# A change to a kernel

A Trainium2 kernel in raw Bass for eight cores. Each change is traced through the code before it is run; then its result is given, and at the end why.

## The inputs

From the reference program:

~~~python
D_MODEL = 1024
BATCH = 4
SEQ = 4096
DEPTH = 1
CTX_LEN = 256
GRID_W = 64
HG_HEADS = 8
HG_HEAD_DIM = 128
HG_WIDTH = HG_HEADS * HG_HEAD_DIM
CONV_WIDTH = 1024
CONV_K = 3
MIX_WIDTH = HG_WIDTH + CONV_WIDTH
HG_COLS = 5 * HG_WIDTH
CONV_COLS = 4 * CONV_WIDTH
IN_COLS = HG_COLS + CONV_COLS
CHUNK = 64
EPS = 1e-6
def setup_inputs(seed: int = 0) -> dict:
    key = jax.random.key(seed)
    ks = jax.random.split(key, 13)
    f32 = jnp.float32
    x = jax.random.normal(ks[0], (BATCH, SEQ, D_MODEL), f32)
    c = jax.random.normal(ks[1], (BATCH, D_MODEL), f32)
    ctx = jax.random.normal(ks[2], (BATCH, CTX_LEN, D_MODEL), f32)
    c_ctx = jax.random.normal(ks[3], (D_MODEL,), f32)
    norm_w = 1.0 + 0.02 * jax.random.normal(ks[4], (DEPTH, D_MODEL), f32)
    w_ada = 0.5 * D_MODEL ** -0.5 * jax.random.normal(ks[5], (DEPTH, D_MODEL, 3 * D_MODEL), f32)
    b_ada = 0.02 * jax.random.normal(ks[6], (DEPTH, 3 * D_MODEL), f32)
    w_in = D_MODEL ** -0.5 * jax.random.normal(ks[7], (DEPTH, D_MODEL, IN_COLS), f32)
    hg_lb_logits = 0.1 * jax.random.normal(ks[8], (2, DEPTH + 1, HG_WIDTH), f32)
    hg_onorm_w = 1.0 + 0.02 * jax.random.normal(ks[9], (DEPTH, HG_HEAD_DIM), f32)
    conv_w = CONV_K ** -0.5 * jax.random.normal(ks[10], (DEPTH, CONV_K, CONV_WIDTH), f32)
    w_out = MIX_WIDTH ** -0.5 * jax.random.normal(ks[11], (DEPTH, MIX_WIDTH, D_MODEL), f32)
    final_norm_w = 1.0 + 0.02 * jax.random.normal(ks[12], (D_MODEL,), f32)
    return {'x': x, 'c': c, 'ctx': ctx, 'c_ctx': c_ctx, 'norm_w': norm_w, 'w_ada': w_ada,
            'b_ada': b_ada, 'w_in': w_in, 'hg_lb_logits': hg_lb_logits, 'hg_onorm_w': hg_onorm_w,
            'conv_w': conv_w, 'w_out': w_out, 'final_norm_w': final_norm_w}
~~~

## The kernel

This version passes the check below. Parts that the changes do not touch are left out, as marked.

~~~python
import numpy as np
from contextlib import ExitStack
import concourse.bass as bass
import concourse.mybir as mybir
from concourse.bass_utils import run_bass_kernel_spmd
F32 = mybir.dt.float32
BF16 = mybir.dt.bfloat16
AF = mybir.ActivationFunctionType
ALU = mybir.AluOpType
EPS = 1e-6
class Cfg:
    def __init__(self, D=1024, NH=8, NCC=8, T_OWN=2048, T_PRE=2048, T_CTX=256, GRID_W=64):
        self.D, self.NH, self.NCC = D, NH, NCC
# ... lines 14 to 19 left out
def build(cfg):
    D, NH, NCC, KD, NM = cfg.D, cfg.NH, cfg.NCC, cfg.KD, cfg.NM
    T_OWN, T_PRE, T_CTX = cfg.T_OWN, cfg.T_PRE, cfg.T_CTX
    HALF, NHALF = cfg.HALF, cfg.NHALF
    NBO, NBP = T_OWN // 512, T_PRE // 512
    NCO, NCP, NCX = T_OWN // 128, T_PRE // 128, T_CTX // 128
# ... lines 26 to 40 left out
    wout_d = dt("w_out", [128, NM * D])
    fw_d = dt("fw_bc", [128, D])
    out_d = dt("out", [T_OWN, D], "ExternalOutput")
    pe, act, dve, pool, sp = nc.tensor, nc.scalar, nc.vector, nc.gpsimd, nc.sync
    with ExitStack() as es:
        names = """d_lbl d_misc d_fw d_c d_wada0 d_wada1 d_gb d_x0 d_x1 d_x2 d_x3 d_x4 d_x5 d_x6 d_x7
            d_wp0 d_wp1 d_wh0 d_wh1 d_wc0 d_wc1 d_wo0 d_wo1 d_wo2 d_wo3 d_xr0 d_xr1 d_xr2 d_out0 d_out1 d_out2
            g_const g_ones g_lf v_lb a_lb a_c v_c p_ada v_mod v_gate a_sq0 a_ln a_rstd v_xs p_xT a_ev v_ev
            p_z a_sg p_v v_v a_lf v_sc v_e1 a_e1 a_eb v_kh p_kT v_kt p_P v_S
# ... lines 50 to 62 stand in the diff
        modsb = sb(es, "modsb", [128, 2 * KD, 2]); gvec = sb(es, "gvec", [128, KD, 2])
        lbl = sb(es, "lbl", [128, 2, 2, NH]); lbd = sb(es, "lbd", [128, 2, NH])
        oml = sb(es, "oml", [128, 2, NH]); noml = sb(es, "noml", [128, 2, NH])
        onw = sb(es, "onw", [128, 1]); convw = sb(es, "convw", [128, 3, NCC])
        normw = sb(es, "normw", [128, KD]); badafm = sb(es, "badafm", [128, 2 * KD])
        ones_b = sb(es, "ones_b", [128, 128], BF16)
        pb = [es.enter_context(nc.psum_tensor(f"pb{i}", [128, 512], F32)) for i in range(8)]
# ... lines 70 to 84 left out
        for (xd, hT, TT, which, tbase) in segs:
# ... lines 86 to 95 left out
        def consts_pool(e):
            n = 0
            def step(inst):
                return inst.then_inc(S["g_const"], 1)
            step(e.memset(ident_f[:], 0.0))
            e.wait_ge(S["g_const"], 1)
            step(e.affine_select(out=ident_f[:], in_=ident_f[:], pattern=[[-1, 128]], compare_op=ALU.not_equal,
                                 fill=1.0, base=0, channel_multiplier=1))
            e.wait_ge(S["g_const"], 2)
            step(e.tensor_copy(out=ident_b[:], in_=ident_f[:]))
            step(e.memset(maskA, 1.0))
            step(e.memset(maskB, 1.0))
            step(e.memset(scanmask[:], 1.0))
            step(e.memset(ones_b[:], 1.0))
            e.wait_ge(S["g_const"], 7)
            step(e.affine_select(out=maskA, in_=maskA, pattern=[[1, 128]], compare_op=ALU.is_ge,
# ... lines 112 to 118 stand in the diff
            e.dma_start(out=convw[:].rearrange("p a b -> p (a b)"), in_=convw_d[:, :]).then_inc(S["d_misc"], 16)
            e.dma_start(out=normw[:], in_=normw_d[:, :]).then_inc(S["d_misc"], 16)
            e.dma_start(out=badafm[:], in_=badafm_d[:, :]).then_inc(S["d_misc"], 16)
# ... lines 122 to 132 left out
        def stageA_pe(e):
            e.wait_ge(S["v_c"], 2)
            for kind in range(2):
                e.wait_ge(S[f"d_wada{kind}"], 16)
                for jo in range(KD):
                    col = (kind * KD + jo) * 2
                    for ji in range(KD):
                        mm = e.matmul(pb[6][:, col:col + 2], lhsT=wada_sb[kind][:, ji, jo * 128:(jo + 1) * 128],
                                      rhs=sc2[:, ji, :], start=(ji == 0), stop=(ji == KD - 1))
                mm.then_inc(S["p_ada"], 1)
            e.wait_ge(S["d_wada0"], 32)
            for hf in range(NHALF):
                for ji in range(KD):
                    mm = e.matmul(pb[4 + hf][:, 0:HALF], lhsT=screp[:, ji, :], rhs=wada_sb[0][:, ji, hf * HALF:(hf + 1) * HALF],
                                  start=(ji == 0), stop=(ji == KD - 1))
                mm.then_inc(S["p_ada"], 1)
# ... lines 149 to 159 left out
        def stageA_act(e):
# ... lines 161 to 165 left out
            for gi, (xd, hT, which, xi0, t0, G) in enumerate(xgroups):
# ... lines 167 to 175 left out
                for j in range(0, KD, 2):
                    e.wait_ge(S["p_xT"], gi * KD + j + 1)
                    e.activation(out=hT_slice(hT, j, t0, G), in_=pb[0][:, 0:G * 128], func=AF.Identity,
                                 scale=gvec[:, j, which:which + 1], bias=modsb[:, j, which:which + 1]).then_inc(S["a_ev"], 1)
# ... lines 180 to 233 left out
        for hd in range(NH):
# ... lines 235 to 243 left out
        def stageB_pe(e):
            after_stageA(e)
            def state_part(gi, grp):
# ... lines 247 to 253 left out
                for bi, (hd, wg, hT, tok0, n, form, ld, si, vbuf, vt0, first, nv) in enumerate(grp):
# ... lines 255 to 260 left out
                    for i in range(nch):
                        mm = e.matmul(pb[5 + bi][:, 0:128], lhsT=ktokb[jj % 4][:, i, :], rhs=vbuf[:, vt0 + i, :],
                                      start=(i == 0), stop=(i == nch - 1))
                    mm.then_inc(S["p_P"], 1)
            for gi, grp in enumerate(all_groups):
                for bi, (hd, wg, hT, tok0, n, form, ld, si, vbuf, vt0, first, nv) in enumerate(grp):
# ... lines 267 to 271 left out
                    for j in range(KD):
                        mm = e.matmul(pb[jj % 4][:, 0:n], lhsT=wp[hd % 2][:, wg, j, :], rhs=hT[:, j, tok0:tok0 + n],
                                      start=(j == 0), stop=(j == KD - 1))
                    mm.then_inc(S["p_z"], 1)
                    if nv is not None:
                        if hd * NVJ + nv > 0:
                            e.wait_ge(S["v_v"], hd * NVJ + nv)
                        for i in range(n // 128):
                            for j in range(KD):
                                mm = e.matmul(pb[4][:, i * 128:(i + 1) * 128], lhsT=hT[:, j, tok0 + i * 128:tok0 + (i + 1) * 128],
# ... lines 282 to 286 left out
        def stageB_act(e):
            after_stageA(e)
            for gi, grp in enumerate(all_groups):
# ... lines 290 to 295 left out
                for bi, (hd, wg, hT, tok0, n, form, ld, si, vbuf, vt0, first, nv) in enumerate(grp):
# ... lines 297 to 300 left out
                    e.activation(out=lft[jj % 4][:, 1:n + 1], in_=sgt[jj % 4][:, 0:n], func=AF.Ln,
                                 scale=noml[:, ld, hd:hd + 1], bias=1.0).then_inc(S["a_lf"], 1)
# ... lines 303 to 313 left out
        def stageB_dve(e):
# ... lines 315 to 334 left out
            for gi, grp in enumerate(all_groups):
# ... lines 336 to 344 left out
                for bi, (hd, wg, hT, tok0, n, form, ld, si, vbuf, vt0, first, nv) in enumerate(grp):
# ... lines 346 to 350 left out
                    if form == "suf":
                        e.tensor_tensor_scan(out=bb[:, 0:n], data0=ones512[:, 0:n], data1=lf[:, 1:n + 1], initial=0.0,
                                             op0=ALU.mult, op1=ALU.add).then_inc(S["v_sc"], 1)
# ... lines 354 to 358 left out
                    else:
                        e.wait_ge(S["g_lf"], hd + 1)
                        e.tensor_tensor_scan(out=bb[:, 0:n], data0=lf[:, 0:n], data1=ones512[:, 0:n], initial=0.0,
                                             op0=ALU.add, op1=ALU.mult).then_inc(S["v_sc"], 1)
                for bi, (hd, wg, hT, tok0, n, form, ld, si, vbuf, vt0, first, nv) in enumerate(grp):
# ... lines 364 to 367 left out
                    e.scalar_tensor_tensor(out=khat[jj % 4][:, 0:n], in0=sgt[jj % 4][:, 0:n], scalar=oml[:, ld, hd:hd + 1],
                                           in1=bbt[jj % 4][:, 0:n], op0=ALU.mult, op1=ALU.mult).then_inc(S["v_kh"], 1)
# ... lines 370 to 392 left out
        U1 = NH * NBO
        ymixT = sb(es, "ymixT", [128, NM, T_OWN], BF16)
        wh = [sb(es, f"wh{i}", [128, 5 * KD * 128], BF16) for i in range(2)]
        wc = [sb(es, f"wc{i}", [128, 4 * KD * 128], BF16) for i in range(2)]
# ... lines 397 to 410 stand in the diff
        vh = sb(es, "vh", [128, NCO, 128], BF16)
        SpF = sb(es, "SpF", [128, NCO, 128], BF16); SpG = sb(es, "SpG", [128, 4, 128], BF16)
# ... lines 413 to 425 stand in the diff
            return 3 - t % 4 if (t // 4) % 2 else t % 4
        def dF(hd):
            return 0 if hd % 2 else 1
# ... lines 429 to 433 left out
        for s in range(NS):
            n, m, t = s, s - 1, s - 4
            kinds = []
            if s < NE:
                P1, CV = n < U1, 0 <= m < U1
# ... lines 439 to 450 left out
        def bank_of(kind, i):
            return PRJ[ring_at[(kind, i)] % 4]
# ... lines 453 to 458 left out
        wog = [wh[0][:, 0:4 * D]] + [hT_own[:, b, :, :].rearrange("p j t -> p (j t)") for b in range(3)]
        wo4 = [w.rearrange("p (m d) -> p m d", m=4) for w in wog]
        hT3 = hT_own[:, 3, :, :].rearrange("p j t -> p (j t)")
# ... lines 462 to 468 stand in the diff
        tiles = [4 * blk2(U1 - 4 + j) + i for j in range(4) for i in range(4)]
        MORD = list(range(NH - 1)) + list(range(NH, NM)) + [NH - 1]
        def stageC_pe(e):
            after_stageB(e)
            def proj(kind, i, w, b):
                bank = take_bank(e, kind, i)
                for j in range(KD):
                    mm = e.matmul(bank[:, :], lhsT=w[:, j, :], rhs=hT_own[:, b, j, :], start=(j == 0), stop=(j == KD - 1))
                mm.then_inc(S["p_" + kind], 1)
            def keysT(s, n, t):
                if s > 1:
                    e.wait_ge(S["a_kt"], s - 1)
                if t >= 0:
                    e.wait_ge(S["v_k"], 2 * unit_of(t) + 2)
                    for x in range(4):
                        c = 4 * blk2(t) + x
                        tr = e.transpose(out=KT[:, x * 128:(x + 1) * 128], in_=kh[:, 1 - dF(t // 4), c * 128:(c + 1) * 128], identity=ident_b[:])
                if n < U1:
                    e.wait_ge(S["v_k"], 2 * n + 1)
                    for x in range(4):
# ... lines 489 to 512 stand in the diff
                if 2 * t + p > 0:
                    e.wait_ge(S["v_m"], 2 * t + p)
                for x in range(2):
                    c = 4 * blk2(t) + 2 * p + x
                    for d in range(2):
                        mm = e.matmul(AT[:, (2 * x + d) * 128:(2 * x + d + 1) * 128], lhsT=kh[:, d, c * 128:(c + 1) * 128],
                                      rhs=qh[:, d, c * 128:(c + 1) * 128], start=True, stop=True)
                mm.then_inc(S["p_AT"], 1)
            def heads_out(t):
                hd, dG = t // 4, 1 - dF(t // 4)
                e.wait_ge(S["v_m"], 2 * t + 2)
                e.wait_ge(S["g_SF"], 4 * (unit_of(t) + 1))
                if t > 0:
                    e.wait_ge(S["v_fin"], t)
                for k, c in enumerate(order(dG, blk2(t))):
                    x = c % 4
                    o = OO[:, x * 128:(x + 1) * 128]
                    cs = slice(c * 128, (c + 1) * 128)
                    e.matmul(o, lhsT=vh[:, c, :], rhs=am[:, x // 2, x % 2, 0, :], start=True, stop=False)
                    e.matmul(o, lhsT=vh[:, c, :], rhs=am[:, x // 2, x % 2, 1, :], start=False, stop=False)
                    e.matmul(o, lhsT=SpF[:, c, :], rhs=qh[:, 1 - dG, cs], start=False, stop=False)
                    e.wait_ge(S["g_SG"], 4 * t + k + 1)
                    mm = e.matmul(o, lhsT=SpG[:, k, :], rhs=qh[:, dG, cs], start=False, stop=True)
                mm.then_inc(S["p_o"], 1)
# ... lines 537 to 543 stand in the diff
                if P1:
                    hd, b, w = n // 4, blk1(n), wh4[(n // 4) % 2]
                    if n % 4 == 0:
                        e.wait_ge(S[f"d_wh{hd % 2}"], 16 * (hd // 2 + 1))
                if CV:
                    cc, bm, wv = m // 4, blk1(m), wc4[(m // 4) % 2]
# ... lines 550 to 552 left out
                if P1:
                    proj("g", n, w[:, 3], b)
                if n >= 1:
# ... lines 556 to 568 stand in the diff
                    scores(t, 1)
                if CV:
                    proj("h", m, wv[:, 0], bm)
                if P1:
                    bank = take_bank(e, "v", n)
                    for x in range(4):
                        for j in range(KD):
                            mm = e.matmul(bank[:, x * 128:(x + 1) * 128], lhsT=hT_own[:, b, j, x * 128:(x + 1) * 128],
                                          rhs=w[:, 4, j, :], start=(j == 0), stop=(j == KD - 1))
                    mm.then_inc(S["p_v2"], 1)
# ... lines 579 to 586 left out
            for s in range(NE, NS):
                j, t = s - NE, s - 4
                P2 = t < U1
                for x in range(8):
                    q = 8 * j + x
                    i, hf = tiles[q // 2], q % 2
                    bank = take_bank(e, "out", q)
                    for k, mi in enumerate(MORD):
                        if q == 0 and mi % 4 == 0:
                            e.wait_ge(S[f"d_wo{mi // 4}"], 16)
                        if q == 0 and mi == NM - 1:
                            e.wait_ge(S["g_yc"], U1)
                        if x == 0 and mi == NH - 1:
                            e.wait_ge(S["g_y"], U1 - 3 + j)
                        mm = e.matmul(bank[:, :], lhsT=ymixT[:, mi, i * 128:(i + 1) * 128], rhs=wo4[mi // 4][:, mi % 4, hf * HALF:(hf + 1) * HALF],
                                      start=(k == 0), stop=(k == NM - 1))
                    mm.then_inc(S["p_out"], 1)
# ... lines 604 to 611 stand in the diff
                        heads_out(t)
                    if P2 and x == 4:
                        sumsq(t)
        def stageC_act(e):
            after_stageB(e)
            def keys_copy(s, n, t):
                e.wait_ge(S["p_kT2"], s)
                if n > 0 and s > 1:
                    e.wait_ge(S["p_PF"], min(n, U1))
                if t > 0:
                    e.wait_ge(S["p_PG"], t)
                lo, hi = (0 if t >= 0 else 4), (8 if n < U1 else 4)
                e.activation(out=kt[:, lo:hi, :], in_=KT[:, lo * 128:hi * 128].rearrange("p (a b) -> p a b", b=128), func=AF.Copy).then_inc(S["a_kt"], 1)
            def squares(t):
# ... lines 626 to 632 stand in the diff
                    e.wait_ge(S["g_y"], t)
                e.activation(out=rs[:], in_=bank_of("one", t)[:, :], func=AF.Ln, scale=1.0 / 128, bias=EPS).then_inc(S["a_rl"], 1)
                e.wait_ge(S["a_rl"], t + 1)
                e.activation(out=rs[:], in_=rs[:], func=AF.Exp, scale=-0.5).then_inc(S["a_rs"], 1)
            for s in range(NE):
                n, m, t = s, s - 1, s - 4
                P1, CV = n < U1, 0 <= m < U1
                hd, b = n // 4, blk1(n)
                if CV:
                    e.wait_ge(S["p_gt"], m + 1)
                    if m >= 2:
                        e.wait_ge(S["g_yc"], m - 1)
                    e.activation(out=cgt[m % 2][:], in_=bank_of("gt", m)[:, :], func=AF.Sigmoid).then_inc(S["a_sgt"], 1)
# ... lines 646 to 653 stand in the diff
                    e.wait_ge(S["p_z0"], n + 1)
                    if n > 0:
                        e.wait_ge(S["v_k"], 2 * n)
                    e.activation(out=sg[:, 0, :], in_=bank_of("z0", n)[:, :], func=AF.Sigmoid, scale=-1.0).then_inc(S["a_s0"], 1)
                    e.wait_ge(S["p_z1"], n + 1)
                    e.activation(out=sg[:, 1, :], in_=bank_of("z1", n)[:, :], func=AF.Sigmoid, scale=-1.0).then_inc(S["a_s1"], 1)
                    if n > 0:
# ... lines 661 to 670 stand in the diff
                if CV:
                    e.wait_ge(S["p_h"], m + 1)
# ... lines 673 to 678 stand in the diff
                    e.wait_ge(S["p_v2"], n + 1)
                    if t >= 0:
                        e.wait_ge(S["p_o"], t + 1)
                    e.activation(out=vh[:, 4 * b:4 * b + 4, :], in_=bank_of("v", n)[:, :].rearrange("p (a b) -> p a b", b=128),
                                 func=AF.Copy).then_inc(S["a_v"], 1)
                    e.wait_ge(S["v_sF"], n + 1)
                    if n >= 2:
                        e.wait_ge(S["v_UF"], 4 * (n - 1))
                        e.wait_ge(S["g_SF"], 4 * (n - 1))
                    e.activation(out=rF[n % 2][:], in_=sF[n % 2][:], func=AF.Exp).then_inc(S["a_rF"], 1)
                    if n % 4 == 3:
                        e.wait_ge(S["v_sG"], hd + 1)
                        if hd >= 2:
# ... lines 692 to 707 stand in the diff
                i, k = tiles[p], p % 3
                e.wait_ge(S["g_yx"], p + 1)
                if p == 0:
                    e.wait_ge(S["p_bg"], U1)
                e.activation(out=junk3, in_=yt[k], func=AF.Square, accum_out=fs[:, 0, p:p + 1]).then_inc(S["a_fsq"], 1)
                e.wait_ge(S["a_fsq"], p + 1)
                e.activation(out=fs[:, 1, p:p + 1], in_=fs[:, 0, p:p + 1], func=AF.Ln, scale=1.0 / D, bias=EPS).then_inc(S["a_fln"], 1)
                e.wait_ge(S["a_fln"], p + 1)
                e.activation(out=fs[:, 2, p:p + 1], in_=fs[:, 1, p:p + 1], func=AF.Exp, scale=-0.5).then_inc(S["a_frs"], 1)
# ... lines 717 to 730 left out
        def stageC_dve(e):
            after_stageB(e)
            e.wait_ge(S["g_const"], 9)
            e.wait_ge(S["g_bb"], 3)
            u3 = u[:].rearrange("p (r t) -> p r t", t=GW)
            a3 = acc[:].rearrange("p (r t) -> p r t", t=GW)
            def states_F(n):
# ... lines 738 to 740 left out
                for k, c in enumerate(order(dF(hd), blk1(n))):
                    v = 4 * n + k
                    cur = Sst[:, 2 * hd + dF(hd), :] if v % 16 == 0 else UF[:, (v - 1) % 2, :]
                    if v >= 2:
                        e.wait_ge(S["g_SF"], v)
                    if v > 0:
                        e.wait_ge(S["v_UF"], v)
                    e.scalar_tensor_tensor(out=UF[:, v % 2, :], in0=cur, scalar=rF[n % 2][:, c % 4:c % 4 + 1],
                                           in1=PP[:, (c % 4) * 128:(c % 4 + 1) * 128], op0=ALU.mult, op1=ALU.add).then_inc(S["v_UF"], 1)
            def states_G(t):
                hd = t // 4
                e.wait_ge(S["p_PG"], t + 1)
                e.wait_ge(S["a_rG"], hd + 1)
                for k, c in enumerate(order(1 - dF(hd), blk2(t))):
                    v = 4 * t + k
                    cur = Sst[:, 2 * hd + 1 - dF(hd), :] if v % 16 == 0 else UG[:, (v - 1) % 2, :]
                    if v >= 2:
                        e.wait_ge(S["g_SG"], v)
                    if v > 0:
                        e.wait_ge(S["v_UG"], v)
                    e.scalar_tensor_tensor(out=UG[:, v % 2, :], in0=cur, scalar=rG[hd % 2][:, c:c + 1],
                                           in1=PP[:, (c % 4) * 128:(c % 4 + 1) * 128], op0=ALU.mult, op1=ALU.add).then_inc(S["v_UG"], 1)
            def mask_scores(t, p):
                e.wait_ge(S["p_AT"], 2 * t + p + 1)
                if t > 0:
                    e.wait_ge(S["p_o"], t)
                e.tensor_tensor(out=am[:, p].rearrange("p x d c -> p x (d c)"), in0=AT[:, :].rearrange("p (x y) -> p x y", x=2),
                                in1=mask2[:].rearrange("p (o a) b -> p o (a b)", o=1).to_broadcast([128, 2, 256]),
                                op=ALU.mult).then_inc(S["v_m"], 1)
            def finish(t):
                e.wait_ge(S["a_rs"], t + 1)
# ... lines 772 to 805 stand in the diff
                    e.wait_ge(S["a_sgt"], m + 1)
# ... lines 807 to 850 stand in the diff
                if hf == 0 and p >= 3:
                    e.wait_ge(S["v_ot"], p - 2)
                e.tensor_tensor(out=yt[p % 3][:, hf * HALF:(hf + 1) * HALF], in0=bank_of("out", q)[:, 0:HALF],
                                in1=gate_bc[:, hf * HALF:(hf + 1) * HALF], op=ALU.mult).then_inc(S["v_yt"], 1)
            def scaled(p):
                if p == 0:
                    e.wait_ge(S["d_fw"], 16)
                if p < 3:
                    e.wait_ge(S["p_bg"], U1)
# ... lines 860 to 862 left out
                e.scalar_tensor_tensor(out=ot[p % 3], in0=yt[p % 3], scalar=fs[:, 2, p:p + 1], in1=fw_bc,
                                       op0=ALU.mult, op1=ALU.mult).then_inc(S["v_ot"], 1)
            taps(U1 - 1)
            finish(NE - 5)
            e.wait_ge(S["v_gate"], NHALF)
            e.wait_ge(S["p_v2"], U1)
            e.wait_ge(S["g_q"], 2 * U1)
            for s in range(NE, NS):
                j, t = s - NE, s - 4
                P2 = t < U1
                gated(4 * j, 0)
                if j > 0:
# ... lines 875 to 882 stand in the diff
                scaled(4 * j)
                gated(4 * j + 1, 1)
# ... lines 885 to 892 left out
            scaled(NCO - 1)
        def stageC_pool(e):
# ... lines 895 to 899 left out
            def load_wo(g):
                e.dma_start(out=wog[g], in_=wout_d[:, 4 * g * D:4 * (g + 1) * D], max_dma_last_dim=4096).then_inc(S[f"d_wo{g}"], 16)
# ... lines 902 to 908 stand in the diff
            def states_F(n):
                hd = n // 4
# ... lines 911 to 913 left out
                for k, c in enumerate(order(dF(hd), blk1(n))):
                    v = 4 * n + k
                    cur = Sst[:, 2 * hd + dF(hd), :] if v % 16 == 0 else UF[:, (v - 1) % 2, :]
                    if v % 16 != 0:
                        e.wait_ge(S["v_UF"], v)
                    e.tensor_scalar(out=SpF[:, c, :], in0=cur, scalar1=rF[n % 2][:, c % 4:c % 4 + 1], scalar2=0.0,
                                    op0=ALU.mult, op1=ALU.add).then_inc(S["g_SF"], 1)
            def states_G(t):
                hd = t // 4
                e.wait_ge(S["a_rG"], hd + 1)
                if t > 0:
                    e.wait_ge(S["p_o"], t)
                for k, c in enumerate(order(1 - dF(hd), blk2(t))):
                    v = 4 * t + k
                    cur = Sst[:, 2 * hd + 1 - dF(hd), :] if v % 16 == 0 else UG[:, (v - 1) % 2, :]
                    if v % 16 != 0:
                        e.wait_ge(S["v_UG"], v)
                    e.tensor_scalar(out=SpG[:, k, :], in0=cur, scalar1=rG[hd % 2][:, c:c + 1], scalar2=0.0,
                                    op0=ALU.mult, op1=ALU.add).then_inc(S["g_SG"], 1)
            def gate_out(t):
                hd, tk = t // 4, slice(blk2(t) * 512, (blk2(t) + 1) * 512)
                e.wait_ge(S["v_fin"], t + 1)
                e.tensor_tensor(out=ymixT[:, hd, tk], in0=rs[:], in1=ymixT[:, hd, tk], op=ALU.mult).then_inc(S["g_y"], 1)
# ... lines 937 to 955 stand in the diff
                hd, b = n // 4, blk1(n)
                if n % 4 == 1 and n >= 5 and hd + 1 < NH:
                    e.wait_ge(S["p_v2"], 4 * hd)
                    load_wh(hd + 1)
                if s % 4 == 2 and s >= 6 and (s - 2) // 4 + 1 < NCC:
                    e.wait_ge(S["p_bg"], 4 * ((s - 2) // 4))
                    load_wc((s - 2) // 4 + 1)
                if s == U1 - 3:
                    e.wait_ge(S["p_v2"], U1 - 4)
                    load_wo(0)
                if s >= U1 - 2:
# ... lines 967 to 995 stand in the diff
                e.tensor_tensor(out=yt[p % 3], in0=yt[p % 3], in1=xr[p % 3], op=ALU.add).then_inc(S["g_yx"], 1)
            conv_out(U1 - 1)
            gate_out(NE - 5)
            for s in range(NE, NS):
                j, t = s - NE, s - 4
                P2 = t < U1
                if j > 0:
                    residual(4 * j - 1)
                if P2:
                    states_G(t)
# ... lines 1006 to 1011 left out
        def stageC_sp(e):
            after_stageB(e)
            e.wait_ge(S["v_k"], 2 * U1)
            e.dma_start(out=fw_bc, in_=fw_d[:, :]).then_inc(S["d_fw"], 16)
            def load_x(p):
                i = tiles[p]
                if p >= 3:
                    e.wait_ge(S["g_yx"], p - 2)
                elif p < 2:
                    e.wait_ge(S["p_bg"], U1 - 4)
                else:
                    e.wait_ge(S["g_q"], 2 * U1)
# ... lines 1024 to 1032 left out
            for k in range(3):
                e.wait_ge(S[f"d_out{k}"], 16 * len(range(k, NCO, 3)))
# ... lines 1035 to 1040 left out
def host_prep(cfg, inp, b, s, HGW, CW):
    D, NH, NCC, KD, NM = cfg.D, cfg.NH, cfg.NCC, cfg.KD, cfg.NM
# ... lines 1043 to 1079 left out
    for hd in range(NH):
        h0 = hd * 128
        wpre[hd, :, 0], wpre[hd, :, 1], wpre[hd, :, 2] = grp(o_zA + h0), grp(o_zB + h0), grp(o_i + h0)
        for gi, off in enumerate([o_q, o_zA, o_zB, o_g, o_i]):
# ... lines 1084 to 1117 left out
~~~

## The check

Each version is built for the chip and then run in the instruction-level simulator with its race detector on. The run must end, and the outputs must be finite and agree with the reference within bounds. A version can fail by a data race, a semaphore race, a deadlock, NaN or inf, wrong values, a read of memory that it has not written, or a refusal by the build. The simulator fills memory that was never written with NaN and refuses most reads of bytes that still belong to an earlier tile. The race detector takes semaphore waits and drains, with what follows from them, as order. Queue order serves between TensorE's matmuls and transposes, except in the row-tile case below; on another engine it does not order a compute instruction's write after an earlier compute instruction's read, whatever the distance. It also counts as data races, when nothing orders them, two engines on one PSUM bank and 32-partition quadrant, reads included; two matmuls from different row tiles of one tiling mode into one bank and quadrant; and two Pool instructions in which different Q7 cores both read or both write the same 16 partitions, the cores being counted from each operand's start partition. A wait on an engine's compute instruction covers its earlier compute instructions. Most reads of SBUF or PSUM bytes last written under another tensor's name are refused, padding included.

## Change 1, to the kernel above

~~~diff
--- before.py
+++ after.py
@@ -50,13 +50,13 @@
             p_gt p_g p_z0 p_z1 p_q p_h p_v2 p_cg p_one p_bg p_kT2 p_PF p_PG p_AT p_o p_out
             a_sgt a_sgg a_kt a_s0 a_s1 a_ln2 a_q a_hs a_sq a_v a_rF a_rG a_ep a_en a_rl a_rs a_fsq a_fln a_frs
             v_k v_c1 v_c2 v_t2 v_t3 v_sil v_fin v_UF v_UG v_m v_sc2 v_mr v_sF v_sG v_u v_yt v_ot
-            g_bb g_q g_yc g_SF g_SG g_y g_sub g_acc g_yx""".split()
+            g_bb g_q g_yc g_SF g_SG g_y g_acc g_yx""".split()
         S = {n: es.enter_context(nc.semaphore(n)) for n in names}
         sb = lambda st, n, s, d=F32: st.enter_context(nc.sbuf_tensor("s_" + n, s, d))
         ident_f = sb(es, "ident_f", [128, 128]); ident_b = sb(es, "ident_b", [128, 128], BF16)
         mask2 = sb(es, "mask2", [128, 2, 128])
         maskA = mask2[:, 0, :]; maskB = mask2[:, 1, :]
-        scanmask = sb(es, "scanmask", [128, 516])
+        scanmask = sb(es, "scanmask", [128, 260])
         hT_own = sb(es, "hT_own", [128, NBO, KD, 512], BF16)
         Sst = sb(es, "Sst", [128, 2 * NH, 128])
         gate_bc = sb(es, "gate_bc", [128, D])
@@ -112,7 +112,7 @@
                                  fill=0.0, base=0, channel_multiplier=-1))
             step(e.affine_select(out=maskB, in_=maskB, pattern=[[-1, 128]], compare_op=ALU.is_ge,
                                  fill=0.0, base=0, channel_multiplier=1))
-            step(e.memset(scanmask[:].rearrange("p (c t) -> p c t", t=129)[:, :, 0:1], 0.0))
+            step(e.memset(scanmask[:].rearrange("p (c t) -> p c t", t=65)[:, :, 0:1], 0.0))
         def stageA_sp(e):
             e.dma_start(out=lbl[:].rearrange("p a b c -> p (a b c)"), in_=lbl_d[:, :]).then_inc(S["d_lbl"], 16)
             e.dma_start(out=onw[:], in_=onw_d[:, :]).then_inc(S["d_misc"], 16)
@@ -397,14 +397,14 @@
         wh4 = [t[:].rearrange("p (g j c) -> p g j c", g=5, j=KD) for t in wh]
         wc4 = [t[:].rearrange("p (g j c) -> p g j c", g=4, j=KD) for t in wc]
         sg = sb(es, "sg", [128, 2, 512])
-        BB = sb(es, "BB", [128, 2, 4, 129])
+        BB = sb(es, "BB", [128, 2, 524])
         EP = sb(es, "EP", [128, 2, 512])
-        EN = BB[:].rearrange("p a b c -> p (a b c)")[:, 0:1024].rearrange("p (a b) -> p a b", a=2)
+        EN = sb(es, "EN", [128, 2, 512])
         qf = sb(es, "qf", [128, 512])
-        sgg = sb(es, "sgg", [128, 512])
+        sgg = EP[:, 0, :]
         u = sb(es, "u", [128, 512]); acc = sb(es, "acc", [128, 512])
         cgt = [sb(es, f"cgt{i}", [128, 512]) for i in range(2)]
-        mid = sb(es, "mid", [128, 2, NCO + 2]); rest = sb(es, "rest", [128, 2, NCO + 2])
+        nmid = sb(es, "nmid", [128, 2, NCO + 2]); rest = sb(es, "rest", [128, 2, NCO + 2])
         sF = [sb(es, f"sF{i}", [128, 4]) for i in range(2)]; rF = [sb(es, f"rF{i}", [128, 4]) for i in range(2)]
         sG = sb(es, "sG", [128, NCO]); rG = [sb(es, f"rG{i}", [128, NCO]) for i in range(2)]
         kh = sb(es, "kh", [128, 2, T_OWN], BF16); qh = sb(es, "qh", [128, 2, T_OWN], BF16)
@@ -413,13 +413,23 @@
         kt = sb(es, "kt", [128, 8, 128], BF16)
         UF = sb(es, "UF", [128, 2, 128]); UG = sb(es, "UG", [128, 2, 128])
         am = sb(es, "am", [128, 2, 2, 2, 128], BF16)
-        sq = sb(es, "sq", [128, 512], BF16)
+        sq = acc[:, 0:256].bitcast(BF16)
         rs = sb(es, "rs", [128, 512])
         PRJ = pb[0:4]
         KT = pb[4][:, :].bitcast(BF16)
         PP, AT, OO = pb[5], pb[6], pb[7]
         NS = U1 + 5
         NE = U1 + 1
+        HB = 261
+        def lf_view(k):
+            return BB[:, k, 0:2 * HB + 2].rearrange("p (h s) -> p h s", s=HB + 1)[:, :, 0:260].rearrange("p h (c t) -> p h c t", t=65)[:, :, :, 0:64]
+        def b_view(k, d):
+            return BB[:, k, 1 - d:1 - d + 2 * HB].rearrange("p (h s) -> p h s", s=HB)[:, :, 0:260].rearrange("p h (c t) -> p h c t", t=65)[:, :, :, 0:64]
+        def b_col(k, base):
+            return BB[:, k, base:base + 260].rearrange("p (c t) -> p c t", t=65)[:, :, 0] if base + 260 <= 524 else \
+                BB[:, k, base - 64:base + 196].rearrange("p (c t) -> p c t", t=65)[:, :, 64]
+        def by_half(ap):
+            return ap.rearrange("p (c h t) -> p h c t", h=2, t=64)
         def blk1(n):
             return n % 4 if (n // 4) % 2 else 3 - n % 4
         def blk2(t):
@@ -462,7 +472,7 @@
         yt = [wh[1][:, 0:2 * D].bitcast(F32), wh[1][:, 2 * D:4 * D].bitcast(F32), hT3[:, 0:2 * D].bitcast(F32)]
         junk3 = hT3[:, 2 * D:4 * D].bitcast(F32)
         xr = [wc[0][:, 0:2 * D].bitcast(F32), wc[0][:, 2 * D:4 * D].bitcast(F32),
-              BB[:].rearrange("p a b c -> p (a b c)")[:, 0:D]]
+              BB[:].rearrange("p a b -> p (a b)")[:, 0:D]]
         ot = [wc[1][:, 0:2 * D].bitcast(F32), wc[1][:, 2 * D:4 * D].bitcast(F32), EP[:].rearrange("p a b -> p (a b)")]
         fw_bc = sg[:].rearrange("p a b -> p (a b)")
         fs = sb(es, "fs", [128, 3, NCO])
@@ -489,24 +499,22 @@
                         c = 4 * blk1(n) + x
                         tr = e.transpose(out=KT[:, (4 + x) * 128:(5 + x) * 128], in_=kh[:, dF(n // 4), c * 128:(c + 1) * 128], identity=ident_b[:])
                 tr.then_inc(S["p_kT2"], 1)
+            def outer_G(n, t):
+                e.wait_ge(S["a_kt"], t + 4)
+                e.wait_ge(S["v_UF"], min(4 * n, 4 * U1))
+                for x in range(4):
+                    mm = e.matmul(PP[:, x * 128:(x + 1) * 128], lhsT=kt[:, x, :], rhs=vh[:, 4 * blk2(t) + x, :], start=True, stop=True)
+                mm.then_inc(S["p_PG"], 1)
             def outer_F(n, t):
                 e.wait_ge(S["a_kt"], n + 1)
                 e.wait_ge(S["a_v"], n + 1)
-                if t > 0:
-                    e.wait_ge(S["v_UG"], 4 * t)
+                if t >= 0:
+                    e.wait_ge(S["v_UG"], 4 * t + 4)
                 if n > 0:
                     e.wait_ge(S["v_UF"], 4 * n)
                 for x in range(4):
                     mm = e.matmul(PP[:, x * 128:(x + 1) * 128], lhsT=kt[:, 4 + x, :], rhs=vh[:, 4 * blk1(n) + x, :], start=True, stop=True)
                 mm.then_inc(S["p_PF"], 1)
-            def outer_G(n, t):
-                e.wait_ge(S["a_kt"], t + 4)
-                e.wait_ge(S["v_UF"], min(4 * (n + 1), 4 * U1))
-                if t > 0:
-                    e.wait_ge(S["v_UG"], 4 * t)
-                for x in range(4):
-                    mm = e.matmul(PP[:, x * 128:(x + 1) * 128], lhsT=kt[:, x, :], rhs=vh[:, 4 * blk2(t) + x, :], start=True, stop=True)
-                mm.then_inc(S["p_PG"], 1)
             def scores(t, p):
                 e.wait_ge(S["v_k"], 2 * unit_of(t) + 2)
                 e.wait_ge(S["g_q"], 2 * unit_of(t) + 2)
@@ -537,7 +545,7 @@
             def sumsq(t):
                 bank = take_bank(e, "one", t)
                 e.wait_ge(S["a_sq"], t + 1)
-                e.matmul(bank[:, :], lhsT=ones_b[:], rhs=sq[:], start=True, stop=True).then_inc(S["p_one"], 1)
+                e.matmul(bank[:, :], lhsT=ones_b[:], rhs=sq, start=True, stop=True).then_inc(S["p_one"], 1)
             for s in range(NE):
                 n, m, t = s, s - 1, s - 4
                 P1, CV = n < U1, 0 <= m < U1
@@ -556,13 +564,14 @@
                     keysT(s, n - 1, t)
                 if P1:
                     proj("z0", n, w[:, 1 + dF(hd)], b)
-                if n >= 1:
-                    outer_F(n - 1, t)
+                if t >= 0:
+                    outer_G(n - 1, t)
                 if P1:
                     proj("z1", n, w[:, 2 - dF(hd)], b)
                 if t >= 0:
                     scores(t, 0)
-                    outer_G(n - 1, t)
+                if n >= 1:
+                    outer_F(n - 1, t)
                 if P1:
                     proj("q", n, w[:, 0], b)
                 if t >= 0:
@@ -604,8 +613,8 @@
                     if P2 and x == 0:
                         keysT(s, U1, t)
                     if P2 and x == 1:
+                        outer_G(U1, t)
                         scores(t, 0)
-                        outer_G(U1, t)
                     if P2 and x == 2:
                         scores(t, 1)
                     if P2 and x == 3:
@@ -626,7 +635,8 @@
                 e.wait_ge(S["p_o"], t + 1)
                 if t > 0:
                     e.wait_ge(S["p_one"], t)
-                e.activation(out=sq[:], in_=OO[:, :], func=AF.Square).then_inc(S["a_sq"], 1)
+                e.wait_ge(S["g_yc"], min(t + 3, U1))
+                e.activation(out=sq, in_=OO[:, :], func=AF.Square).then_inc(S["a_sq"], 1)
             def rstd_heads(t):
                 e.wait_ge(S["p_one"], t + 1)
                 if t > 0:
@@ -646,8 +656,9 @@
                 if P1:
                     e.wait_ge(S["p_g"], n + 1)
                     if n > 0:
-                        e.wait_ge(S["v_sil"], n)
-                    e.activation(out=sgg[:], in_=bank_of("g", n)[:, :], func=AF.Sigmoid).then_inc(S["a_sgg"], 1)
+                        e.wait_ge(S["v_k"], 2 * n)
+                        e.wait_ge(S["g_q"], 2 * n)
+                    e.activation(out=sgg, in_=bank_of("g", n)[:, :], func=AF.Sigmoid).then_inc(S["a_sgg"], 1)
                 if n >= 1:
                     keys_copy(s, n - 1, t)
                 if P1:
@@ -661,10 +672,13 @@
                         e.wait_ge(S["g_q"], 2 * n)
                     else:
                         e.wait_ge(S["g_bb"], 3)
+                    if n > 0:
+                        e.wait_ge(S["v_mr"], 4 * n)
+                        e.wait_ge(S["a_en"], 2 * n)
                     for k in range(2):
                         d = dF(hd) if k == 0 else 1 - dF(hd)
                         e.wait_ge(S[f"a_s{k}"], n + 1)
-                        e.activation(out=BB[:, k, :, 1:129], in_=sg[:, k, :].rearrange("p (c t) -> p c t", t=128), func=AF.Ln,
+                        e.activation(out=lf_view(k), in_=by_half(sg[:, k, :]), func=AF.Ln,
                                      scale=noml[:, d, hd:hd + 1], bias=1.0).then_inc(S["a_ln2"], 1)
                     e.wait_ge(S["p_q"], n + 1)
                     e.activation(out=qf[:], in_=bank_of("q", n)[:, :], func=AF.Copy).then_inc(S["a_q"], 1)
@@ -673,6 +687,14 @@
                     if m > 0:
                         e.wait_ge(S["v_c2"], m)
                     e.activation(out=u[:], in_=bank_of("h", m)[:, :], func=AF.Copy).then_inc(S["a_hs"], 1)
+                if P1:
+                    for k in range(2):
+                        d = dF(hd) if k == 0 else 1 - dF(hd)
+                        e.wait_ge(S["v_sc2"], 4 * n + 2 * k + 2)
+                        if k == 0:
+                            e.wait_ge(S["v_sil"], n + 1)
+                        e.activation(out=by_half(EP[:, k, :]), in_=b_view(k, d), func=AF.Exp).then_inc(S["a_ep"], 1)
+                        e.activation(out=by_half(EN[:, k, :]), in_=b_view(k, d), func=AF.Exp, scale=-1.0).then_inc(S["a_en"], 1)
                 if t >= 0:
                     squares(t)
                 if P1:
@@ -692,16 +714,6 @@
                             e.wait_ge(S["v_UG"], 16 * (hd - 1))
                             e.wait_ge(S["g_SG"], 16 * (hd - 1))
                         e.activation(out=rG[hd % 2][:], in_=sG[:], func=AF.Exp).then_inc(S["a_rG"], 1)
-                    e.wait_ge(S["g_sub"], 2 * n + 2)
-                    for k in range(2):
-                        off = 1 if (dF(hd) if k == 0 else 1 - dF(hd)) == 0 else 0
-                        e.activation(out=EP[:, k, :].rearrange("p (c t) -> p c t", t=128), in_=BB[:, k, :, off:off + 128],
-                                     func=AF.Exp).then_inc(S["a_ep"], 1)
-                    e.wait_ge(S["a_ep"], 2 * n + 2)
-                    for k in range(2):
-                        off = 1 if (dF(hd) if k == 0 else 1 - dF(hd)) == 0 else 0
-                        e.activation(out=BB[:, k, :, off:off + 128], in_=BB[:, k, :, off:off + 128],
-                                     func=AF.Exp, scale=-1.0).then_inc(S["a_en"], 1)
                 if t >= 0:
                     rstd_heads(t)
             def rstd_rows(p):
@@ -772,34 +784,30 @@
                 e.scalar_tensor_tensor(out=rs[:], in0=OO[:, :], scalar=onw[:, 0:1], in1=rs[:], op0=ALU.mult, op1=ALU.mult).then_inc(S["v_fin"], 1)
             def keys(n):
                 hd = n // 4
-                e.wait_ge(S["a_en"], 2 * n + 2)
                 if n >= 4:
                     e.wait_ge(S["p_AT"], 2 * (n - 4) + 2)
                     e.wait_ge(S["p_kT2"], n)
                 for k in range(2):
                     d = dF(hd) if k == 0 else 1 - dF(hd)
-                    off = 1 - d
-                    dec = EP[:, k, :].rearrange("p (c t) -> p c t", t=128) if d == 1 else BB[:, k, :, off:off + 128]
-                    e.scalar_tensor_tensor(out=kh[:, d, blk1(n) * 512:(blk1(n) + 1) * 512].rearrange("p (c t) -> p c t", t=128),
-                                           in0=sg[:, k, :].rearrange("p (c t) -> p c t", t=128), scalar=oml[:, d, hd:hd + 1],
-                                           in1=dec, op0=ALU.mult, op1=ALU.mult).then_inc(S["v_k"], 1)
+                    e.wait_ge(S["a_en"], 2 * n + k + 1)
+                    e.scalar_tensor_tensor(out=kh[:, d, blk1(n) * 512:(blk1(n) + 1) * 512], in0=sg[:, k, :],
+                                           scalar=oml[:, d, hd:hd + 1], in1=EP[:, k, :] if d == 1 else EN[:, k, :],
+                                           op0=ALU.mult, op1=ALU.mult).then_inc(S["v_k"], 1)
             def taps(m):
                 cc = m // 4
+                e.wait_ge(S["p_bg"], m + 1)
+                e.wait_ge(S["v_t2"], m + 1)
+                e.tensor_tensor(out=cgt[m % 2][:], in0=bank_of("bg", m)[:, :], in1=cgt[m % 2][:], op=ALU.mult).then_inc(S["v_t3"], 1)
                 e.wait_ge(S["g_acc"], m + 1)
                 e.scalar_tensor_tensor(out=a3[:, :, 1:GW], in0=u3[:, :, 0:GW - 1], scalar=convw[:, 0, cc:cc + 1], in1=a3[:, :, 1:GW],
                                        op0=ALU.mult, op1=ALU.add).then_inc(S["v_c1"], 1)
                 e.wait_ge(S["v_c1"], m + 1)
                 e.scalar_tensor_tensor(out=a3[:, :, 0:GW - 1], in0=u3[:, :, 1:GW], scalar=convw[:, 2, cc:cc + 1], in1=a3[:, :, 0:GW - 1],
                                        op0=ALU.mult, op1=ALU.add).then_inc(S["v_c2"], 1)
-                e.wait_ge(S["p_bg"], m + 1)
-                e.wait_ge(S["v_t2"], m + 1)
-                e.tensor_tensor(out=cgt[m % 2][:], in0=bank_of("bg", m)[:, :], in1=cgt[m % 2][:], op=ALU.mult).then_inc(S["v_t3"], 1)
             for s in range(NE):
                 n, m, t = s, s - 1, s - 4
                 P1, CV = n < U1, 0 <= m < U1
                 hd, b = n // 4, blk1(n)
-                if n >= 1:
-                    keys(n - 1)
                 if m >= 1:
                     taps(m - 1)
                 if CV:
@@ -807,44 +815,47 @@
                     e.tensor_tensor(out=cgt[m % 2][:], in0=bank_of("gt", m)[:, :], in1=cgt[m % 2][:], op=ALU.mult).then_inc(S["v_t2"], 1)
                 if P1:
                     e.wait_ge(S["a_sgg"], n + 1)
-                    e.tensor_tensor(out=ymixT[:, hd, b * 512:(b + 1) * 512], in0=bank_of("g", n)[:, :], in1=sgg[:], op=ALU.mult).then_inc(S["v_sil"], 1)
+                    e.tensor_tensor(out=ymixT[:, hd, b * 512:(b + 1) * 512], in0=bank_of("g", n)[:, :], in1=sgg, op=ALU.mult).then_inc(S["v_sil"], 1)
                 if t >= 1:
                     finish(t - 1)
+                if t >= 0:
+                    states_G(t)
+                    mask_scores(t, 0)
                 if n >= 1:
                     states_F(n - 1)
                 if t >= 0:
-                    mask_scores(t, 0)
-                    states_G(t)
                     mask_scores(t, 1)
                 if P1:
                     for k in range(2):
                         e.wait_ge(S["a_ln2"], 2 * n + k + 1)
-                        X = BB[:, k].rearrange("p c t -> p (c t)")
-                        e.tensor_tensor_scan(out=X, data0=X, data1=scanmask[:, :], initial=0.0, op0=ALU.add, op1=ALU.mult).then_inc(S["v_sc2"], 1)
-                        e.wait_ge(S["v_sc2"], 2 * n + k + 1)
-                        e.tensor_copy(out=mid[:, k, 1 + 4 * b:5 + 4 * b], in_=BB[:, k, :, 64]).then_inc(S["v_mr"], 1)
-                        e.tensor_tensor(out=rest[:, k, 1 + 4 * b:5 + 4 * b], in0=BB[:, k, :, 128], in1=BB[:, k, :, 64],
-                                        op=ALU.subtract).then_inc(S["v_mr"], 1)
+                        X0, X1 = BB[:, k, 0:260][:, ::-1], BB[:, k, HB:HB + 260]
+                        e.tensor_tensor_scan(out=X0, data0=scanmask[:, :], data1=X0, initial=0.0, op0=ALU.mult, op1=ALU.subtract).then_inc(S["v_sc2"], 1)
+                        e.tensor_tensor_scan(out=X1, data0=scanmask[:, :], data1=X1, initial=0.0, op0=ALU.mult, op1=ALU.add).then_inc(S["v_sc2"], 1)
+                        e.wait_ge(S["v_sc2"], 4 * n + 2 * k + 2)
+                        e.tensor_copy(out=nmid[:, k, 1 + 4 * b:5 + 4 * b], in_=b_col(k, 0)).then_inc(S["v_mr"], 1)
+                        e.tensor_copy(out=rest[:, k, 1 + 4 * b:5 + 4 * b], in_=b_col(k, HB + 64)).then_inc(S["v_mr"], 1)
                     e.wait_ge(S["v_mr"], 4 * n + 4)
                     if n >= 2:
                         e.wait_ge(S["a_rF"], n - 1)
                     if dF(hd) == 0:
-                        e.tensor_tensor(out=sF[n % 2][:], in0=mid[:, 0, 1 + 4 * b:5 + 4 * b], in1=rest[:, 0, 4 * b:4 * b + 4],
-                                        op=ALU.add).then_inc(S["v_sF"], 1)
+                        e.tensor_tensor(out=sF[n % 2][:], in0=rest[:, 0, 4 * b:4 * b + 4], in1=nmid[:, 0, 1 + 4 * b:5 + 4 * b],
+                                        op=ALU.subtract).then_inc(S["v_sF"], 1)
                     else:
-                        e.tensor_tensor(out=sF[n % 2][:], in0=rest[:, 0, 1 + 4 * b:5 + 4 * b], in1=mid[:, 0, 2 + 4 * b:6 + 4 * b],
-                                        op=ALU.add).then_inc(S["v_sF"], 1)
+                        e.tensor_tensor(out=sF[n % 2][:], in0=rest[:, 0, 1 + 4 * b:5 + 4 * b], in1=nmid[:, 0, 2 + 4 * b:6 + 4 * b],
+                                        op=ALU.subtract).then_inc(S["v_sF"], 1)
                     if n % 4 == 3:
                         if hd > 0:
                             e.wait_ge(S["a_rG"], hd)
                         if dF(hd) == 1:
-                            e.tensor_tensor(out=sG[:], in0=mid[:, 1, 1:NCO + 1], in1=rest[:, 1, 0:NCO], op=ALU.add).then_inc(S["v_sG"], 1)
+                            e.tensor_tensor(out=sG[:], in0=rest[:, 1, 0:NCO], in1=nmid[:, 1, 1:NCO + 1], op=ALU.subtract).then_inc(S["v_sG"], 1)
                         else:
-                            e.tensor_tensor(out=sG[:], in0=rest[:, 1, 1:NCO + 1], in1=mid[:, 1, 2:NCO + 2], op=ALU.add).then_inc(S["v_sG"], 1)
+                            e.tensor_tensor(out=sG[:], in0=rest[:, 1, 1:NCO + 1], in1=nmid[:, 1, 2:NCO + 2], op=ALU.subtract).then_inc(S["v_sG"], 1)
                 if CV:
                     e.wait_ge(S["p_cg"], m + 1)
                     e.wait_ge(S["a_hs"], m + 1)
                     e.tensor_tensor(out=u[:], in0=bank_of("cg", m)[:, :], in1=u[:], op=ALU.mult).then_inc(S["v_u"], 1)
+                if P1:
+                    keys(n)
             def gated(p, hf):
                 q = 2 * p + hf
                 e.wait_ge(S["p_out"], q + 1)
@@ -875,8 +886,8 @@
                     scaled(4 * j - 1)
                 gated(4 * j, 1)
                 if P2:
+                    states_G(t)
                     mask_scores(t, 0)
-                    states_G(t)
                 gated(4 * j + 1, 0)
                 if P2:
                     mask_scores(t, 1)
@@ -902,7 +913,7 @@
             load_wh(0)
             load_wc(0)
             e.memset(BB[:], 0.0).then_inc(S["g_bb"], 1)
-            e.memset(mid[:], 0.0).then_inc(S["g_bb"], 1)
+            e.memset(nmid[:], 0.0).then_inc(S["g_bb"], 1)
             e.memset(rest[:], 0.0).then_inc(S["g_bb"], 1)
             load_wh(1)
             load_wc(1)
@@ -937,19 +948,18 @@
             def conv_out(m):
                 tk = slice(blk1(m) * 512, (blk1(m) + 1) * 512)
                 e.wait_ge(S["v_t3"], m + 1)
+                e.wait_ge(S["v_c2"], m + 1)
                 e.tensor_tensor(out=ymixT[:, NH + m // 4, tk], in0=acc[:], in1=cgt[m % 2][:], op=ALU.mult).then_inc(S["g_yc"], 1)
             def queries(n):
                 hd, b = n // 4, blk1(n)
-                e.wait_ge(S["a_en"], 2 * n + 2)
+                e.wait_ge(S["v_k"], 2 * n + 2)
                 e.wait_ge(S["a_q"], n + 1)
                 if n >= 4:
                     e.wait_ge(S["p_o"], n - 3)
                 for k in range(2):
                     d = dF(hd) if k == 0 else 1 - dF(hd)
-                    off = 1 - d
-                    dec = EP[:, k, :].rearrange("p (c t) -> p c t", t=128) if d == 0 else BB[:, k, :, off:off + 128]
-                    e.tensor_tensor(out=qh[:, d, b * 512:(b + 1) * 512].rearrange("p (c t) -> p c t", t=128),
-                                    in0=qf[:].rearrange("p (c t) -> p c t", t=128), in1=dec, op=ALU.mult).then_inc(S["g_q"], 1)
+                    e.tensor_tensor(out=qh[:, d, b * 512:(b + 1) * 512], in0=qf[:],
+                                    in1=EP[:, k, :] if d == 0 else EN[:, k, :], op=ALU.mult).then_inc(S["g_q"], 1)
             for s in range(NE):
                 n, m, t = s, s - 1, s - 4
                 P1, CV = n < U1, 0 <= m < U1
@@ -967,29 +977,24 @@
                     e.wait_ge(S["p_bg"], s - 1)
                     e.wait_ge(S["p_v2"], s - 1)
                     load_wo(s - U1 + 3)
-                if n >= 1:
-                    queries(n - 1)
                 if m >= 1:
                     conv_out(m - 1)
+                if t >= 0:
+                    states_G(t)
+                if t >= 1:
+                    gate_out(t - 1)
                 if n >= 1:
                     states_F(n - 1)
-                if t >= 1:
-                    gate_out(t - 1)
-                if t >= 0:
-                    states_G(t)
-                if P1:
-                    for k in range(2):
-                        off = 1 if (dF(hd) if k == 0 else 1 - dF(hd)) == 0 else 0
-                        e.wait_ge(S["v_mr"], 4 * n + 2 * k + 2)
-                        e.tensor_tensor(out=BB[:, k, :, off:off + 128], in0=BB[:, k, :, off:off + 128],
-                                        in1=mid[:, k, 1 + 4 * b:5 + 4 * b].rearrange("p (c o) -> p c o", o=1).to_broadcast([128, 4, 128]),
-                                        op=ALU.subtract).then_inc(S["g_sub"], 1)
                 if CV:
                     e.wait_ge(S["v_u"], m + 1)
                     if m > 0:
                         e.wait_ge(S["g_yc"], m)
+                    if t >= 0:
+                        e.wait_ge(S["p_one"], t + 1)
                     e.tensor_scalar(out=acc[:], in0=u[:], scalar1=convw[:, 1, m // 4:m // 4 + 1], scalar2=0.0,
                                     op0=ALU.mult, op1=ALU.add).then_inc(S["g_acc"], 1)
+                if P1:
+                    queries(n)
             def residual(p):
                 e.wait_ge(S["v_yt"], 2 * p + 2)
                 e.wait_ge(S[f"d_xr{p % 3}"], 16 * (p // 3 + 1))
~~~

### Trace

1. The hunks, in order.
 - Semaphores: g_sub goes. scanmask is [128,260] with zeros every 65.
 - Buffers: BB becomes [128,2,524]; EN is its own tensor; sgg aliases EP[:,0,:]; mid becomes nmid; sq aliases acc[:,0:256].
 - Helpers: HB, lf_view, b_view, b_col and by_half are added. xr[2] is re-sliced.
 - PE: outer_G moves before outer_F, with changed waits; the tail has the same swap.
 - ACT: a g_yc wait enters squares; sgg waits change; the Ln goes into lf_view; the exps move before squares.
 - DVE: keys(n) moves to the end of its own step; v_t3 comes first in taps; states_G comes earlier; two scans per k.
 - Pool: conv_out waits v_c2; the subtraction is gone; acc waits p_one; queries(n) moves to the end.

2. Does the layout give the same numbers? lf_view splits 524 into two halves of 262. First-half tokens land at 65c+0..63. Second-half tokens land at 262+65c+t, which relative to 261 is 1+65c+t. X0 is 0:260 reversed; cell 65c+64 sits at reversed index 195-65c, where the mask is 0. X1 resets at cell 65c. Neither reset cell is written by the Ln, and the memset of BB leaves it zero; the scan rewrites it as zero.
 Stage B's two scan forms give (data0 op0 state) op1 data1, so X0 becomes mask*state - lf, a negated suffix sum, and X1 a prefix sum.

3. b_view with d=0 starts at 1: half 0 gives minus the sum over t+1..63, half 1 the inclusive prefix. With d=1 it starts at 0: minus the sum over t..63, then the exclusive prefix. The old prefix minus mid gives exactly these. b_col(k,0) is -mid. b_col(k,325) has 585 > 524, so it takes 261:521 at column 64, the second-half sum. "rest - nmid" equals the old rest + mid. The largest slice end is 524, in bounds.

4. Is BB protected? The Ln of unit n waits v_mr 4n (DVE copies of n-1, and the scans before them) and a_en 2n (ACT's own exp reads). The exps wait v_sc2 4n+2k+2, two increments per k. Unit 0: 2 and 4; unit 31: 126 and 128. The counts agree. xr[2] loads after g_q 64; queries wait v_k, which follows the DVE copies and a_en. Ordered.

5. EP and sgg. The sigmoid into EP[:,0] waits v_k 2n and g_q 2n, all readers of n-1. The exp over it waits v_sil n+1, after DVE read sgg. EP[:,1] and EN are behind the same v_k and g_q waits. keys waits a_en 2n+k+1, which also covers the earlier EP exp. queries waits v_k 2n+2, hence both exps. ot[2] over EP comes after DVE waits g_q 64. No gap remains here.

6. acc and sq. In step s, conv_out(s-2) raises g_yc to s-1; squares(s-4) waits min(s-1,32). Step 4: 3; step 32: 31; step 33: 32, met by conv_out(31) before Pool's tail. conv_out follows v_c2, so the taps are finished. PE reads sq, and acc for m is written only after p_one t+1, which covers ACT's write through a_sq. At s=32 this is p_one 29. The bitcast yields 512 bf16, as the matmul needs.

7. PP. outer_G(s-1,t) waits v_UF 4(s-1): step 4 needs 12, from states_F(2) in step 3. outer_F waits v_UG 4t+4, after which states_G(t) has finished reading. In the tail there is no outer_F: what orders outer_G(30) at s=34 after states_G(29)'s reads? g_SG 120 alone is not enough, since Pool's v=119 waits v_UG 119, not 120. But heads_out(29) waits v_m 60, and the swapped DVE order puts states_G before both mask_scores, so that wait covers v=119.

8. outer_G lost its place behind outer_F's a_v wait. At s=4, t=0 it reads vh of unit 3. It waits a_kt 4, raised by step 4's keys_copy, which follows unit 3's vh copy on ACT; the wait covers the earlier instruction. Middle case s=16 is alike. Closed.

9. Reuse of kh and qh. Unit n overwrites the block that t=n-4 reads in the same step. keys waits p_AT 2(n-4)+2 and p_kT2 n; n=4 gives 2 and 4, both raised in step 4. queries waits p_o n-3, which covers scores and heads_out. Phase 2 starts a head at s=4hd+4 and needs unit s-1, finished one step earlier.

10. DVE writes after own reads: nmid and rest at unit n follow sF and sG of n-1. ACT's rF and rG waited v_sF and v_sG before the Ln of n, and DVE waits that Ln. Ordered.

11. Can the engines circle? In step s Pool's states_G, gate_out and states_F precede the p_one wait. heads_out needs g_SG, g_SF and v_m, none behind p_one. squares stands after the exps, which need v_sc2, and that precedes v_u and keys on DVE. v_sil is early. v_t3 is no longer behind g_acc, so the bg bank is freed early. v_u needs p_cg and a_hs; a_hs precedes the exps. PE's lines 579-586 and the ring table are left out; whether sumsq stands before or after cg, no cycle forms.

12. Space. EN +4096, BB +64, sgg -2048, sq -1024, scanmask -1024: net +64 bytes. The printed persistent and stage C tensors come to about 212,500 bytes: weights 36,864, ymixT 65,536, hT_own 32,768, kh and qh 16,384, sg, BB, EP and EN 16,480, the rest 44,468. The Trainium skill gives about 208 KiB usable. About 300 bytes remain before padding; left-out tensors could matter, but the printed ones fit.

13. Legality. ACT patterns have a partition and three free dims. The scan uses a step of -1 in place, element on element; nothing printed forbids it. No Pool operand is in PSUM.

14. Weighing: the riskiest access is outer_G's write of PP in the tail, closed by heads_out's "e.wait_ge(S["v_m"], 2 * t + 2)" with states_G ahead of the masks. Left over are the small space margin and the hidden ring waits. The forecast is a pass.

Verdict before the run: it passes the check (chance of passing: 83 in 100).

### Result

The version passed the check. It also gave the right result on a Trainium2 chip.

## Why change 1 passed

A near version failed with a data race:

~~~text
RaceCondition: Single-core race (core 0)
READ(s_acc) without proper synchronization with prior op WRITE(s_acc) which is Pool instruction #45, but this READ is only synchronized with Pool instructions through #43.
Prior Instruction I-114 :  PL TensorScalarPtr out=[dt.float32@s_acc_set:[[512, 128], [1, 512]]] in=[dt.float32@s_u_set:[[512, 128], [1, 512]], dt.float32@s_convw_set+8:[[24, 128], [1, 1]], 0] op0=AluOpType.mult reverse0=False op1=AluOpType.add reverse1=False apply_transpose=False is_tensor_scalar_addr=False is_scalar_tensor_tensor=False is_tensor_tensor_scan=False negate_second_output=False  update:S[g_acc]++1
[cut]
~~~

From that version to this one:

~~~diff
--- before.py
+++ after.py
@@ -949,4 +949,5 @@
                 tk = slice(blk1(m) * 512, (blk1(m) + 1) * 512)
                 e.wait_ge(S["v_t3"], m + 1)
+                e.wait_ge(S["v_c2"], m + 1)
                 e.tensor_tensor(out=ymixT[:, NH + m // 4, tk], in0=acc[:], in1=cgt[m % 2][:], op=ALU.mult).then_inc(S["g_yc"], 1)
             def queries(n):
~~~

The easiest place to break was `acc`. `taps` now issues the `cgt` product, which raises `v_t3`, before `e.wait_ge(S["g_acc"], m + 1)` and the two `acc` updates. In the kernel before the change that product came last, so `v_t3` at m + 1 also covered both updates and, through `g_acc`, Pool's write of `acc`. After the move `v_t3` at m + 1 says nothing about unit m's writes of `acc`, and `conv_out` reads them. The added `e.wait_ge(S["v_c2"], m + 1)` restores the chain: `v_c2` follows `v_c1`, which follows the `g_acc` wait.

The near version lacks only that line. Its message names a READ(s_acc) and Pool's TensorScalarPtr write of `s_acc`, instruction #45 with update `g_acc`, while the reader is ordered only through Pool #43. The reader is not printed, but it is `conv_out`: the DVE updates wait `g_acc`, PE's read through `sq` comes after `g_yc`, and the one added line, which removes the report, stands directly before `conv_out`'s read. The deciding rule is from the check's statement and the message: only semaphore waits and drains, with what follows from them, give order here, and Pool's own queue does not order this pair. DVE's updates of `acc` would be unordered with that read too (only this one report is printed).

The other moved accesses close as well: `squares` writes `sq` over `acc` after `g_yc`, and the next write of `acc` waits `p_one`.

The trace in hindsight. The forecast was right. Step 6 decided it: "conv_out follows v_c2, so the taps are finished" is the very line the near version lacks, though the step did not say that the move of `v_t3` made it necessary.

One remark is false, without effect on the forecast: step 1 says that "the tail has the same swap", but in the tail `outer_G` moves ahead of `scores(t, 0)`, and there is no `outer_F` there, as step 7 itself says. Recounted and right: `g_yc` 3, 31 and 32 at steps 4, 32 and 33; `v_sc2` 126 and 128; `v_m` 60; `b_col` 261:521; the sum 212,500 of about 208 KiB.

Step 11 rested on the left-out lines 579-586 and the ring table, step 12 on left-out tensors, and step 13 on "nothing printed forbids it" for the reversed scan. The pass settles the deadlock, space and legality doubts, and the chip gave the right result.

To carry over. When a change moves a signalling instruction ahead of others on its engine, list every wait on that semaphore and check which earlier writes it used to cover; each consumer of those writes, even on the engine that first wrote them (TensorE's own matmuls and transposes apart), must still be ordered after them by a wait or an explicit drain, or by what follows from one.
